# A change to a kernel

A Trainium2 kernel in raw Bass for eight cores. Each change is traced through the code before it is run; then its result is given, and at the end why.

## The inputs

From the reference program:

~~~python
D_MODEL = 4096
BATCH = 4
SEQ = 2048
DEPTH = 1
MIX_WIDTH = D_MODEL
HEAD_DIM = 128
CONV_WIDTH = MIX_WIDTH // 2
GMLP_WIDTH = MIX_WIDTH - CONV_WIDTH
CONV_GROUPS = CONV_WIDTH // HEAD_DIM
GMLP_HEADS = GMLP_WIDTH // HEAD_DIM
CONV_K = 3
CHUNK = 128
D_FF = 4 * D_MODEL
IN_PROJ_WIDTH = 3 * CONV_WIDTH + 2 * GMLP_WIDTH
EPS = 1e-5
kernel_name = "hybrid_shortconv_gmlp_block"
def setup_inputs(seed: int = 0) -> dict:
    key = jax.random.key(seed)
    ks = jax.random.split(key, 13)
    f32 = jnp.float32
    x = jax.random.normal(ks[0], (BATCH, SEQ, D_MODEL), f32)
    mix_norm_g = 1.0 + 0.02 * jax.random.normal(ks[1], (DEPTH, D_MODEL), f32)
    w_in = jax.random.normal(ks[2], (DEPTH, D_MODEL, IN_PROJ_WIDTH), f32) * D_MODEL ** -0.5
    conv_w = jax.random.normal(ks[3], (DEPTH, CONV_K, CONV_WIDTH), f32) * CONV_K ** -0.5
    spatial_w = jax.random.normal(ks[4], (DEPTH, GMLP_HEADS, CHUNK, CHUNK), f32) * (0.5 * CHUNK ** -0.5)
    spatial_b = 1.0 + 0.02 * jax.random.normal(ks[5], (DEPTH, GMLP_HEADS, CHUNK), f32)
    conv_out_norm_g = 1.0 + 0.02 * jax.random.normal(ks[6], (DEPTH, CONV_WIDTH), f32)
    gmlp_out_norm_g = 1.0 + 0.02 * jax.random.normal(ks[7], (DEPTH, GMLP_WIDTH), f32)
    w_out = jax.random.normal(ks[8], (DEPTH, MIX_WIDTH, D_MODEL), f32) * MIX_WIDTH ** -0.5
    mlp_norm_g = 1.0 + 0.02 * jax.random.normal(ks[9], (DEPTH, D_MODEL), f32)
    w_up = jax.random.normal(ks[10], (DEPTH, D_MODEL, D_FF), f32) * D_MODEL ** -0.5
    w_down = jax.random.normal(ks[11], (DEPTH, D_FF, D_MODEL), f32) * D_FF ** -0.5
    final_norm_g = 1.0 + 0.02 * jax.random.normal(ks[12], (D_MODEL,), f32)
    return {"x": x, "mix_norm_g": mix_norm_g, "w_in": w_in, "conv_w": conv_w,
            "spatial_w": spatial_w, "spatial_b": spatial_b,
            "conv_out_norm_g": conv_out_norm_g, "gmlp_out_norm_g": gmlp_out_norm_g,
            "w_out": w_out, "mlp_norm_g": mlp_norm_g, "w_up": w_up, "w_down": w_down,
            "final_norm_g": final_norm_g}
~~~

## The kernel

This version passes the check below. Parts that the changes do not touch are left out, as marked.

~~~python
import numpy as np
from contextlib import ExitStack
import concourse.bass as bass
import concourse.mybir as mybir
from concourse.bass_utils import run_bass_kernel_spmd
F32 = mybir.dt.float32
BF16 = mybir.dt.bfloat16
AF = mybir.ActivationFunctionType
ALU = mybir.AluOpType
AXX = mybir.AxisListType.X
D = 4096
TOK = 1024
HT = 512
KC = 32
CW = 2048
DFF = 16384
EPS = 1e-5
NP = 16
NRS = 17
PSZ = 7
NPAR = 177
PL = {1: 0, 2: 1, 7: 2, 5: 3, 4: 4, 3: 5, 6: 6}
Q11, Q21, Q12, Q22 = 5, 6, 3, 4
# ... lines 24 to 29 stand in the diff
def visit_list():
    v = []
    std = [(2 * j, 2 * j + 1) for j in range(NP)]
    for hp in range(8):
        v.append(("v", hp, std, CV + 2 * hp, CV + 2 * hp + 1))
        v.append(("u", hp, std, CU + 2 * hp, CU + 2 * hp + 1))
    for j in range(16):
# ... lines 37 to 44 left out
    for s in range(64):
        ps = [(s + i) % 64 for i in range(NP)]
        n = s % 16
        v.append(("dn", s, [(2 * p, 2 * p + 1) for p in ps], 2 * n, 2 * n + 1))
    return v
WMAT = {"v": "in", "u": "in", "ch": "in", "b": "in", "out": "out", "up": "up", "dn": "dn"}
# ... lines 51 to 55 left out
class Buf:
    regions = {}
    def __init__(self, name, region=None, lo=0, size=0):
        self.name = name
        self.region = region
        self.lo, self.hi = lo, lo + size
        self.w = None
        self.r = {}
        if region is not None:
            Buf.regions.setdefault(region, []).append(self)
    def over(self):
        if self.region is None:
            return [self]
        return [b for b in Buf.regions[self.region] if b.lo < self.hi and self.lo < b.hi]
# ... lines 70 to 73 left out
class Prog:
    def __init__(self, nc, es):
        Buf.regions = {}
# ... lines 77 to 83 left out
    def wait(self, eng, tok):
        if tok is None:
            return
        key = (eng, id(tok.sem))
        if self.waited.get(key, 0) >= tok.val:
# ... lines 89 to 91 left out
        self.q[eng].append(lambda e: e.wait_ge(sem, val))
    def deps(self, eng, reads, writes):
        own = self.sems["pe"] if eng == "pe" else None
        for b in reads:
            self.wait(eng, b.w)
        for b in writes:
            for o in b.over():
                if o.w is not None and o.w.sem is not own:
                    self.wait(eng, o.w)
                for t in list(o.r.values()):
                    if t.sem is not own:
                        self.wait(eng, t)
    def commit(self, tok, reads, writes):
        for b in reads:
            old = b.r.get(id(tok.sem))
# ... lines 107 to 111 left out
    def op(self, eng, fn, reads=(), writes=()):
        return self.group(eng, [fn], reads, writes)
    def group(self, eng, fns, reads=(), writes=(), cols=()):
        self.deps(eng, reads, writes)
        self.cnt[eng] += 1
        sem = self.sems[eng]
        tok = Tok(sem, self.cnt[eng])
        for f in fns[:-1]:
            self.q[eng].append(f)
        last = fns[-1]
        self.q[eng].append(lambda e: last(e).then_inc(sem, 1))
# ... lines 123 to 126 left out
    def pe(self, fns, reads=(), writes=()):
        return self.group("pe", fns, reads, writes)
    def act(self, fn, reads=(), writes=(), cols=()):
        return self.group("act", [fn], reads, writes, cols)
    def dve(self, fn, reads=(), writes=()):
        return self.group("dve", [fn], reads, writes)
    def dma(self, eng, dsem, fn, reads=(), writes=()):
        self.deps(eng, reads, writes)
        dsem.val += 16
        sem = dsem.sem
        tok = Tok(sem, dsem.val)
        self.q[eng].append(lambda e: fn(e).then_inc(sem, 16))
        self.commit(tok, reads, writes)
        return tok
def build_nc():
    nc = bass.Bass("TRN2", target_bir_lowering=False)
    dt_in = lambda n, s: nc.dram_tensor(n, s, F32, kind="ExternalInput").ap()
    V = visit_list()
    NV = len(V)
    GRP = [i for i, x in enumerate(V) if x[0] in ("out", "up", "dn") and x[1] == 0]
# ... lines 147 to 159 left out
    ident = dt_in("ident", [128, 128])
    w_cl = dt_in("w_cl", [4, 128, 4096])
    w_st = {m: dt_in("w_" + m, [n, 2, 128, 4096]) for m, n in cnt.items()}
    out = nc.dram_tensor("out", [KC, 128, TOK], F32, kind="ExternalOutput").ap()
    h_d = nc.dram_tensor("h_d", [KC, 128, TOK], F32).ap()
# ... lines 165 to 168 left out
    a_d = nc.dram_tensor("a_d", [DFF // 256, 128, 4 * HT], BF16).ap()
    with ExitStack() as es:
        sb = lambda n, s, d: es.enter_context(nc.sbuf_tensor(n, s, d))
        P = Prog(nc, es)
        newsem = lambda n: DmaSem(es.enter_context(nc.semaphore(n)))
# ... lines 174 to 176 left out
        WA = [sb("WA%d" % i, [128, 4096], BF16) for i in range(3)]
        WB = [sb("WB%d" % i, [128, 4096], BF16) for i in range(2)]
        SU = sb("SU", [128, 5 * 1024], F32)
        TT = sb("TT", [128, T_BYTES // 4], F32)
        pcol = sb("pcol", [128, NPAR], F32)
        pst = [es.enter_context(nc.psum_tensor("ps%d" % i, [128, 512], F32)) for i in range(8)]
        B_ps = [Buf("ps%d" % i) for i in range(8)]
        def view(t, reg, name, lo, n, dt=F32):
# ... lines 185 to 189 left out
        def tv(name, lo, n, dt=F32):
            assert lo + n * (4 if dt == F32 else 2) <= T_BYTES, name
            return view(TT, "T", name, lo, n, dt)
        def th(name, lo):
            ap, _ = view(TT, "T", name, lo, TOK)
            return ap, [Buf("%s_%d" % (name, h), "T", lo + h * 2048, 2048) for h in range(2)]
        SLOT = PSZ * HT * 2
        R = RR[:].bitcast(BF16).rearrange("p (s c) -> p s c", c=PSZ * HT)
        B_R = [[Buf("R%d_%d" % (s, q), "R", s * SLOT + q * HT * 2, HT * 2) for q in range(PSZ)]
               for s in range(NRS)]
# ... lines 200 to 202 left out
        BU = [B_R[u // PSZ][u % PSZ] for u in range(NRS * PSZ)]
        ident_map = [[s * PSZ + q for q in range(PSZ)] for s in range(NRS)]
        cur = {"m": ident_map}
        def remap(old):
            g = [[old[t][PL[p]] for t in range(NP)] for p, _, _ in STEPS]
# ... lines 208 to 213 left out
            m = [sorted(sm[t]) + sorted(qd[t]) for t in range(NP)]
            assert sorted(sum(m, [])) == sorted(sum([old[t] for t in range(NP)], []))
            return m + [ident_map[16]]
        FREED = {0: range(0, 4), 1: range(4, 8), 3: range(8, 10), 4: range(10, 14), 5: range(14, 16)}
        def un(t, q):
            return RU[:, cur["m"][t][q], :]
        def ub(t, q):
            return BU[cur["m"][t][q]]
        def un2(t, q):
            u0, u1 = cur["m"][t][q], cur["m"][t][q + 1]
            return RU[:, u0:u1 + 1:u1 - u0, :]
        SPO = 16 * SLOT
# ... lines 226 to 231 stand in the diff
        s_WB = [newsem("s_WB%d" % i) for i in range(2)]
        su = [view(SU, "SU", "su%d" % i, i * 4096, 2048, BF16) for i in range(5)]
        xst = [view(SU, "SU", "xst%d" % i, i * 4096, TOK) for i in range(5)]
        inv, B_inv = th("inv", 0)
        sqacc, B_sqa = th("sqacc", 4096)
        m1, B_m1 = tv("m1", 8192, HT)
# ... lines 238 to 240 left out
        WmT, B_wm = tv("WmT", 12288, 2048, BF16)
        wm3 = WmT.rearrange("p (h t) -> p h t", t=128)
# ... lines 243 to 246 left out
        spw_f, B_spwf = tv("spw_f", 17408, 2048)
# ... lines 248 to 250 left out
        idt, B_idt = spv("idt", 6144, 128, BF16)
# ... lines 252 to 259 left out
        B_hf = [Buf("hf0", "T", 16392, 2048), Buf("hf1", "T", 16392 + 2048, 2048)]
        B_hfh = Buf("hfh", "T", 16384, 8)
# ... lines 262 to 276 left out
        rr = [tv("rr%d" % i, 4096 + i * 2048, HT) for i in range(2)]
        stg2, B_stg2b = view(TT, "T", "stg2", 16384, PSZ * HT, BF16)
        B_stg2 = [Buf("stg2_%d" % q, "T", 16384 + q * HT * 2, HT * 2) for q in range(PSZ)]
        stg = [(R[:, 16, :], B_R[16]), (stg2, B_stg2)]
        sqf, B_sqf = th("sqf", 0)
        pd = [th("pd%d" % i, 12288 + i * 4096) for i in range(4)]
        invf = [(m1, B_m1), (m4, B_m4)]
        B_const = Buf("const")
        B_hd = [Buf("h_d%d" % i) for i in range(KC)]
        B_yd = [[Buf("y_d%d_%d" % (i, h)) for h in range(2)] for i in range(KC)]
        B_b0 = [[Buf("b0_%d_%d" % (i, h)) for h in range(2)] for i in range(NCL)]
        B_yp = [[Buf("yp%d_%d" % (i, q)) for q in range(4)] for i in range(NP // 2)]
        B_hp = [Buf("hp%d" % i) for i in range(NP)]
        B_ad = [Buf("a_d%d" % i) for i in range(DFF // 256)]
        g1 = pcol[:, 0:32]
        g2 = pcol[:, 32:64]
        gf = pcol[:, 64:96]
        gy = lambda k: pcol[:, 96 + k:97 + k]
        cw = lambda k, j: pcol[:, 128 + k * 16 + j:129 + k * 16 + j]
        ones = pcol[:, 176:177].to_broadcast([128, 128])
        s_x = [newsem("s_x%d" % i) for i in range(5)]
        s_misc = {n: newsem("s_" + n) for n in ("spw", "par", "xh", "idt")}
        s_bias = [newsem("s_bias%d" % i) for i in range(2)]
# ... lines 300 to 305 stand in the diff
        s_yb = newsem("s_yb")
# ... lines 307 to 312 stand in the diff
        deferred = []
        def defer(n, fn):
            deferred.append([n, fn])
        def tick():
            for it in deferred:
                it[0] -= 1
# ... lines 319 to 324 left out
        def tt(eng, o, a, b, op, reads, writes):
            return P.op(eng, lambda e: e.tensor_tensor(out=o, in0=a, in1=b, op=op), reads=reads, writes=writes)
        ADD, SUB, MUL, MAX = ALU.add, ALU.subtract, ALU.mult, ALU.max
        def act(o, i, func, reads, writes, **kw):
            P.act(lambda e: e.activation(out=o, in_=i, func=func, **kw), reads=reads, writes=writes)
        mb = {"n": 0, "one": False}
        def misc_bank():
            i = 7 if mb["one"] else 6 + mb["n"] % 2
            mb["n"] += 1
            return pst[i], B_ps[i]
        def mm1(bnk, lo, n, pairs, reads, bb, first=True, last=True):
            fns = []
            for i, (l, r) in enumerate(pairs):
                fns.append(lambda e, l=l, r=r, i=i: e.matmul(
                    bnk[:, lo:lo + n], lhsT=l, rhs=r, start=first and i == 0,
                    stop=last and i == len(pairs) - 1))
            P.pe(fns, reads=reads, writes=[bb])
        def col_sums(src, bsrc, h):
            bnk, bb = misc_bank()
            mm1(bnk, 0, HT, [(ones, src[:, h * HT:(h + 1) * HT])], [bsrc[h], B_const], bb)
            return bnk, bb
        def rms_row(src, bsrc, dst, bdst, width):
            for h in range(2):
                s = slice(h * HT, (h + 1) * HT)
                bnk, bb = col_sums(src, bsrc, h)
# ... lines 350 to 353 left out
        def sq_add(src, bsrc, tq, dst, bdst, eng="pool"):
            q, bq = tq
            act(q, src, AF.Square, [bsrc], [bq])
            tt(eng, dst, dst, q, ADD, [bq, bdst], [bdst])
        def combos1(pl3, bp):
            a = pl3[:, 5 * HT:7 * HT].rearrange("p (k t) -> p k t", t=HT)
            P.dve(lambda e: e.tensor_tensor(
                out=pl3[:, 0:2 * HT].rearrange("p (k t) -> p k t", t=HT), in0=a,
                in1=pl3[:, 4 * HT:5 * HT].unsqueeze(1).to_broadcast([128, 2, HT]), op=ADD),
                reads=[bp[5], bp[6], bp[4]], writes=[bp[0], bp[1]])
        def combos2(pl3, bp):
# ... lines 365 to 368 left out
            tt("dve", pl3[:, 3 * HT:4 * HT], pl3[:, 3 * HT:4 * HT], pl3[:, 5 * HT:6 * HT], ADD,
               [bp[3], bp[5]], [bp[3]])
        def sums_a(t):
            m = cur["m"][t]
            if max(m[1] - m[0], m[6] - m[5]) > 63:
                for q in range(2):
                    tt("dve", un(t, q), un(t, 5 + q), un(t, 4), ADD, [ub(t, 5 + q), ub(t, 4)], [ub(t, q)])
                tt("dve", un(t, 2), un(t, 4), un(t, 3), SUB, [ub(t, 3), ub(t, 4)], [ub(t, 2)])
                return
            o, a, b = un2(t, 0), un2(t, 5), un(t, 4).unsqueeze(1).to_broadcast([128, 2, HT])
            P.dve(lambda e: e.tensor_tensor(out=o, in0=a, in1=b, op=ADD),
                  reads=[ub(t, 5), ub(t, 6), ub(t, 4)], writes=[ub(t, 0), ub(t, 1)])
            tt("dve", un(t, 2), un(t, 4), un(t, 3), SUB, [ub(t, 3), ub(t, 4)], [ub(t, 2)])
        def sums_b(t):
# ... lines 383 to 389 stand in the diff
            if which == 0:
                s, t, b, sem = v % 3, WA, B_WA, s_WA
            else:
# ... lines 393 to 404 stand in the diff
            h = int(name[1])
            if v in GRP and name[0] == "b":
                return su[h][0][:, 0:n * 128], su[h][1]
            t, b = (WA[v % 3], B_WA[v % 3]) if name[0] == "a" else (WB[v % 2], B_WB[v % 2])
            return t[:, h * n * 128:(h + 1) * n * 128], b
        def gload(v, h):
            m, i = windex[v]
            n = len(V[v][2]) * 128
            a, b = su[h]
            P.dma("pool", s_gw[h], lambda e: e.dma_start(out=a[:, 0:n], in_=w_st[m][i, 1, :, h * n:(h + 1) * n]),
                  writes=[b])
        def wsum(v, i):
            if v >= NV:
                return
            n = len(V[v][2]) * 128
            x, y, sg = SUMS[i]
            (xa, xb), (ya, yb) = piece(v, x), piece(v, y)
            so, sob = piece(v, "s%d" % i)
            tt("dve", so[:, 0:n], xa, ya, ADD if sg > 0 else SUB, [xb, yb], [sob])
        def run_visit(v, slots, cons, gsz=16, halo=None, hook=None):
            n = len(V[v][2])
            bs = 3 * (v % 2)
            bk = [(pst[bs + i], B_ps[bs + i]) for i in range(3)]
            for st, (pr_, bi, src) in enumerate(STEPS):
                wt, bw = piece(v, src)
                bnk, bb = bk[bi]
                first = pr_ in (1, 5, 7, 4)
                last = pr_ in (1, 3, 2, 6)
                q = PL[pr_]
                for g0 in range(0, n, gsz):
                    g1_ = min(n, g0 + gsz)
                    fns = []
                    wr = [bb]
                    rd = [bw] + [ub(slots[j], q) for j in range(g0, g1_)]
                    for j in range(g0, g1_):
                        fns.append(lambda e, j=j, wt=wt, bnk=bnk, rhs=un(slots[j], q), first=first, last=last: e.matmul(
                            bnk[:], lhsT=wt[:, j * 128:(j + 1) * 128], rhs=rhs,
                            start=first and j == 0, stop=last and j == n - 1, skip_group_check=True))
                        if halo is not None and pr_ in halo:
                            hsrc, hb, hfirst, hlast = halo[pr_]
                            fns.append(lambda e, j=j, wt=wt, hsrc=hsrc, hb=hb, hfirst=hfirst, hlast=hlast: e.matmul(
                                pst[hb][:, 0:2], lhsT=wt[:, j * 128:(j + 1) * 128], rhs=hsrc(j),
                                start=hfirst and j == 0, stop=hlast and j == n - 1, skip_group_check=True))
                    if halo is not None and pr_ in halo:
                        wr = wr + [B_ps[halo[pr_][1]]]
                        rd = rd + [B_xhb, B_hs]
                    P.pe(fns, reads=rd, writes=wr)
                cons[st](bnk, bb)
                if hook is not None:
                    hook(st)
                if v + 1 in GRP:
                    if st in (0, 2):
                        gload(v + 1, st // 2)
                elif v + 1 == TAIL:
# ... lines 459 to 465 stand in the diff
                if st == 6 and v + 1 not in GRP:
                    wload(v + 5 if v + 3 in GRP else v + 3, 1)
                tick()
        TAIL_SUM = {0: (TAIL, 2), 2: (TAIL, 3), 3: (TAIL + 1, 2), 4: (TAIL + 1, 3)}
        def run_group(v, order, evac, after, pre):
            mb["one"] = True
            n0, n1 = len(V[v][2]), len(V[v + 1][2])
# ... lines 473 to 475 left out
            last = [max(t for t, ja, jb in order if (ja, jb)[w] is not None) for w in range(2)]
            first = [min(t for t, ja, jb in order if (ja, jb)[w] is not None) for w in range(2)]
            def mm(w, d, bi, i, t, j):
                q, nm = A[d][i]
                wt, bw = piece(v + w, nm)
                return (lambda e, a=wt[:, j * 128:(j + 1) * 128], r=un(t, q), b=pst[bi], st=t == first[w] and i == 0,
                        sp=t == last[w] and i == 1: e.matmul(b[:], lhsT=a, rhs=r, start=st, stop=sp,
                                                             skip_group_check=True)), [bw, ub(t, q)]
            for t, *js in order:
                pre(t)
                live = [x for x in jobs[:7] if js[x[0]] is not None]
                if t >= min(last):
                    for w, d, bi in live:
                        ms = [mm(w, d, bi, i, t, js[w]) for i in range(2)]
                        P.pe([m[0] for m in ms], reads=ms[0][1] + ms[1][1], writes=[B_ps[bi]])
# ... lines 491 to 506 left out
            for n_, (w, d, bi) in enumerate(jobs):
                evac(w, d, pst[bi], B_ps[bi])
                if n_ == 2:
                    wload(v + 3, 0)
                    wload(v + 3, 1)
            defer(4, lambda: (wload(v + 4, 0), wload(v + 4, 1)))
            for t, *js in order:
                if n0 == len(order) or t > 1:
                    defer(1 + t // 5, lambda t=t: sums_c(t))
            mb["one"] = False
        def base_cons(c11, c12, c21, c22):
            def s0(b, bb):
                act(m1, b[:], AF.Copy, [bb], [B_m1])
            def s1(b, bb):
                tt("dve", m1, m1, b[:], SUB, [bb, B_m1], [B_m1])
            def s3(b, bb):
                tt("dve", m1, b[:], m1, ADD, [bb, B_m1], [B_m1])
                c11(m1, B_m1)
            def s4(b, bb):
                tt("dve", m4, b[:], m1, ADD, [bb, B_m1], [B_m4])
                c12(b[:], bb)
            def s5(b, bb):
                tt("dve", m4, m4, b[:], SUB, [bb, B_m4], [B_m4])
                c21(b[:], bb)
            def s6(b, bb):
                tt("dve", m4, b[:], m4, ADD, [bb, B_m4], [B_m4])
                c22(m4, B_m4)
            return [s0, s1, s1, s3, s4, s5, s6]
        P.dma("act", s_misc["par"], lambda e: e.dma_start(out=pcol[:], in_=par), writes=[B_const])
        B_pcol = B_const
        def xload(k):
            a, b = xst[k % 5]
            P.dma("sp", s_x[k % 5], lambda e: e.dma_start(out=a, in_=xT[k]), writes=[b])
# ... lines 540 to 550 stand in the diff
        for k in range(KC):
            a, b = xst[k % 5]
            s, q = k // 2, xq(k)
            act(plane(s, q, 2), a, AF.Copy, [b, B_const], [B_R[s][q], B_R[s][q + 1]], scale=g1[:, k:k + 1])
            q_, bq = sqx[k % 4]
            if k % 4 == 3:
                tt("dve", q_, a, a, MUL, [b], [bq])
            else:
                act(q_, a, AF.Square, [b], [bq])
            tt("dve", sqacc, sqacc, q_, ADD, [bq] + B_sqa, B_sqa)
# ... lines 561 to 566 stand in the diff
                c0 = (k % 8) * 512 + (i // 2) * 128
                return e.matmul(pst[i][:], lhsT=t[:, c0:c0 + 128], rhs=plane(k // 2, xq(k) + i % 2),
                                start=k == 0, stop=k == KC - 1)
            if not last:
                P.pe([lambda e, i=i, cmm=cmm: cmm(e, i) for i in range(8)],
                     reads=[bt, B_R[s][q], B_R[s][q + 1]], writes=B_ps)
# ... lines 573 to 585 stand in the diff
                    combos2(R[:, s - 1, :], B_R[s - 1])
            if k == 12:
                P.dve(lambda e: e.tensor_tensor(
                    out=xhb.rearrange("p (c h) -> p c h", h=2), in0=xhs.rearrange("p (c h) -> p c h", h=2),
                    in1=g1.unsqueeze(2).to_broadcast([128, 32, 2]), op=MUL),
                    reads=[B_xhs, B_const], writes=[B_xhb])
                xp = xhb.rearrange("p (j r h) -> p j r h", r=2, h=2)
                P.dve(lambda e: e.tensor_tensor(out=hs.rearrange("p (j h) -> p j h", h=2), in0=xp[:, :, 0, :],
# ... lines 594 to 599 stand in the diff
            if n_ % 2 == 0:
                P.dve(lambda e, o=o, i=i: e.tensor_copy(out=o, in_=pst[i][:]), reads=[B_ps[i]], writes=[bo])
            else:
                act(o, pst[i][:], AF.Copy, [B_ps[i]], [bo])
# ... lines 604 to 610 stand in the diff
        wload(2, 1)
        def x_norm():
            rms_row(sqacc, B_sqa, inv, B_inv, D)
            bnk, bb = misc_bank()
            mm1(bnk, 0, 64, [(ones, sqh)], [B_sqh, B_const], bb)
            P.dve(lambda e: e.reduce_sum(out=invh, in_=bnk[:, 0:64].rearrange("p (c h) -> p h c", h=2), axis=AXX),
                  reads=[bb], writes=[B_invh])
            act(invh, invh, AF.Sqrt, [B_invh], [B_invh], scale=1.0 / D, bias=EPS)
            P.dve(lambda e: e.reciprocal(out=invh, in_=invh), reads=[B_invh], writes=[B_invh])
            tt("dve", invh, invh, invh, MUL, [B_invh], [B_invh])
            zero(sqacc, B_sqa)
            P.dma("sp", s_misc["spw"], lambda e: e.dma_start(
                out=spw_f.rearrange("p (h t) -> p h t", t=128), in_=sp_w), writes=[B_spwf])
            P.op("pool", lambda e: e.affine_select(
                out=spw_f.rearrange("p (h t) -> p h t", t=128),
# ... lines 626 to 632 stand in the diff
            if hd < 16:
                P.dma("sp", s_bias[hd % 2], lambda e: e.dma_start(
                    out=biasb[hd % 2][0], in_=sp_b[hd].partition_broadcast(128)), writes=[biasb[hd % 2][1]])
        defer(1, x_norm)
        hsl = lambda h: slice(h * HT, (h + 1) * HT)
        unc = {"n": 0}
        yn = {"n": 0}
        def v_unit(hd, h, src, bsrc):
# ... lines 641 to 643 left out
            tt("dve", g, src, inv[:, hsl(h)], MUL, [bsrc, B_inv[h]], [bg])
            act(c, g, AF.Gelu_apprx_tanh, [bg], [bc])
            def transp():
                tb_, tbb = misc_bank()
                fns = [lambda e, ck=ck: e.matmul(tb_[:, ck * 128:(ck + 1) * 128], lhsT=c[:, ck * 128:(ck + 1) * 128],
                                                 rhs=idt, start=True, stop=True) for ck in range(4)]
                P.pe(fns, reads=[bc, B_idt], writes=[tbb])
                o, bo = gvT[hd % 2]
                act(o[:, h * 4:h * 4 + 4, :], tb_[:].rearrange("p (c e) -> p c e", e=128), AF.Copy, [tbb], [bo])
            defer(2, transp)
        def u_unit(hd, h, src, bsrc):
            g, bg = gu[unc["n"] % 2]
            t_, bt = tb[unc["n"] % 2]
            unc["n"] += 1
            tt("dve", g, src, inv[:, hsl(h)], MUL, [bsrc, B_inv[h]], [bg])
# ... lines 659 to 661 left out
            def spat():
                sb_, sbb = misc_bank()
# ... lines 664 to 674 left out
        def y_out(k, h, t_, bt, tq):
            sem = s_ys[yn["n"] % 4]
            yn["n"] += 1
            P.dma("sp", sem, lambda e: e.dma_start(out=y_d[k, :, hsl(h)], in_=t_), reads=[bt], writes=[B_yd[k][h]])
# ... lines 679 to 689 left out
        def ch_cons(j):
            t, bt = t1[j % 2 if j >= NCL else 0]
            lo = [hf[:, 2:2 + HT], hf[:, 2 + HT:2 + TOK]]
# ... lines 693 to 721 left out
        def b_cons(j):
            def unit(n, h, src, bsrc):
                t, bt = t1[n % 2]
# ... lines 725 to 756 left out
        def norm_a1(h):
            bnk, bb = col_sums(sqacc, B_sqa, h)
            tq, bq = inva[h]
# ... lines 760 to 762 left out
        def norm_a2(h):
            tq, bq = inva[h]
# ... lines 765 to 772 left out
        def ya_norm(c):
            k, h = c // 2, c % 2
            a, b = yr[c % 11]
            iv, biv = inva[h]
# ... lines 777 to 802 left out
            def tile(self, i):
                return self.bufs[self.at(i)]
        def h_store(ring, i0, r, k):
            x, bx = ring.tile(i0 + r)
# ... lines 807 to 809 left out
        def quads(ring, i0):
            (x0, bx0), (x1, bx1) = ring.tile(i0), ring.tile(i0 + 1)
            return {11: (x0[:, hsl(0)], bx0[0]), 21: (x0[:, hsl(1)], bx0[1]),
                    12: (x1[:, hsl(0)], bx1[0]), 22: (x1[:, hsl(1)], bx1[1])}
        def out_cons(ring, i0, tiles, done, plain=False):
            X = quads(ring, i0)
            def unit(d, r, h):
                def f(src, bsrc):
                    a, ba = X[d]
# ... lines 819 to 823 left out
            us = (unit(11, 0, 0), unit(12, 1, 0), unit(21, 0, 1), unit(22, 1, 1))
            return dict(zip((11, 12, 21, 22), us)) if plain else base_cons(*us)
        def dn_plain(ring, i0, tiles):
            X = quads(ring, i0)
            def unit(d):
                a, ba = X[d]
# ... lines 830 to 838 left out
        def acc_cons(ring, i0, tiles, done, first, last):
            X = quads(ring, i0)
# ... lines 841 to 883 left out
        def pair_load(t, src, bsrc, eng="act"):
            us = cur["m"][t][3:]
            runs = []
            for i, u in enumerate(us):
                if runs and (len(runs[-1][1]) == 1 or u - runs[-1][1][-1] == runs[-1][1][1] - runs[-1][1][0]):
                    runs[-1][1].append(u)
                else:
                    runs.append((i, [u]))
            sem = s_R[t]
            P.deps(eng, bsrc, [BU[u] for u in us])
            for i, r in runs:
                step = r[1] - r[0] if len(r) > 1 else 1
                o = RU[:, r[0]:r[-1] + 1:step, :]
                i_ = src[:, i * HT:(i + len(r)) * HT].rearrange("p (u t) -> p u t", t=HT)
                sem.val += 16
                P.q[eng].append(lambda e, o=o, i_=i_: e.dma_start(out=o, in_=i_).then_inc(sem.sem, 16))
            P.commit(Tok(sem.sem, sem.val), bsrc, [BU[u] for u in us])
# ... lines 901 to 904 left out
        def up_cons(f, plain=False):
            pl3, bp = stg[f % 2]
            def unit(r, h, src, bsrc):
                x, bx = rr[h]
# ... lines 909 to 916 left out
            if plain:
                return {11: lambda x, bx: unit(0, 0, x, bx), 12: lambda x, bx: unit(1, 0, x, bx),
                        21: lambda x, bx: unit(0, 1, x, bx), 22: c22}
            return base_cons(lambda x, bx: unit(0, 0, x, bx), lambda x, bx: unit(1, 0, x, bx),
                             lambda x, bx: unit(0, 1, x, bx), c22)
        def a_load(q, eng="act"):
            pair_load(q % NRS, a_d[q % 64], [B_ad[q % 64]], eng)
        rings = {}
        def dn_done(s):
            def done(r, h, x, bx):
                if s >= 48:
                    sq_add(x, bx, rr[h], sqf[:, hsl(h)], B_sqf[h])
            return done
        def tail_sums(t):
            tt("dve", un(t, 1), un(t, 6), un(t, 4), ADD, [ub(t, 6), ub(t, 4)], [ub(t, 1)])
            sums_b(t)
        def unit_bufs(us):
            us = sorted(us)
            near, left, i = [], [], 0
            while i < len(us):
                if i + 1 < len(us) and us[i + 1] == us[i] + 1:
                    near.append((us[i], us[i + 1]))
                    i += 2
                else:
                    left.append(us[i])
                    i += 1
            RF = RR[:].rearrange("p (u t) -> p u t", t=HT // 2)
            return [(RF[:, a:b + 1:b - a, :], [BU[a], BU[b]]) for a, b in near + list(zip(left[::2], left[1::2]))]
        def flat_bufs(ap, reg, n):
            f = ap.bitcast(F32) if ap.dtype != F32 else ap
            return [(f[:, i * HT:(i + 1) * HT].rearrange("p (a t) -> p a t", a=2),
                     [Buf("%s_f%d" % (reg[0], reg[1] + i * 2048), reg[0], reg[1] + i * 2048, 2048)]) for i in range(n)]
# ... lines 949 to 954 stand in the diff
            a, b = fb[h][k]
            P.dma("sp", s_fl[h * NF + k], lambda e: e.dma_start(
                out=a, in_=h_d[k, :, hsl(h)].rearrange("p (a t) -> p a t", a=2)), reads=[B_hd[k]], writes=b)
# ... lines 958 to 964 stand in the diff
            for k in range(n0, len(fb[0])):
# ... lines 966 to 1000 stand in the diff
                    wt, bw = piece(TAIL + w, nm)
                    rd.append(bw)
                    for j in range(NP):
                        fns.append(lambda e, a=wt[:, j * 128:(j + 1) * 128], r=un(slots[w][j], q), b=pst[bi],
                                   st=i == 0 and j == 0, sp=i == len(terms) - 1 and j == NP - 1:
                                   e.matmul(b[:], lhsT=a, rhs=r, start=st, stop=sp, skip_group_check=True))
                        rd.append(ub(slots[w][j], q))
# ... lines 1008 to 1018 stand in the diff
                    tail_sums(PT[1])
# ... lines 1020 to 1028 stand in the diff
                fb[1] += flat_bufs(WB[j][:, 0:2048], ("WB%d" % j, 0), 2)
                j = (TAIL + w) % 3
                fb[1] += flat_bufs(WA[j][:, 2048:4096], ("WA%d" % j, 4096), 2)
            fb[1] += flat_bufs(SU[:, 4096:5120], ("SU", 16384), 2)
            fb[1].append(fb[0][0])
            for k in range(NF - 1):
                fin_load(1, k)
            ev = [prod(0, 0, [("a0", T2), ("s2", A22)], 21, ADD)]
            rec = fin_row(0)
            ev.append(prod(0, 1, [("b1", T2)], 22, ADD))
            ev.append(prod(0, 2, [("s3", A22)], 22, SUB))
            ev.append(prod(1, 3, [("a0", T2), ("s2", A22)], 21, ADD))
            ev.append(prod(1, 4, [("b1", T2)], 22, ADD))
            ev.append(prod(1, 5, [("s3", A22)], 22, SUB))
            ev[0]()
            sq(0, 21)
            rec()
            ks = list(range(NF, KC)) + list(range(NF))
            for k in ks[:12]:
                fin_out(0, k)
            ev[1]()
            ev[2]()
            sq(0, 22)
            for k in ks[12:18]:
                fin_out(0, k)
            ev[3]()
# ... lines 1055 to 1070 stand in the diff
        nxt = {}
        H_ORD = [k for s in range(64) for k in (2 * (s % 16), 2 * (s % 16) + 1)]
        def handover(load):
            m = remap(cur["m"])
            def f(st):
                old, cur["m"] = cur["m"], m
                for t in FREED.get(st, ()):
                    load(t)
                cur["m"] = old
            nxt["m"] = m
            return f
        def start_group(v, kind):
            cur["m"] = nxt["m"]
            (n1, n2), (n3, n4) = V[v][3:5], V[v + 1][3:5]
            order = [(t, t, t) for t in range(NP)]
            if kind == "out":
# ... lines 1087 to 1144 left out
        for v, (kind, i, kp, n1, n2) in enumerate(V):
# ... lines 1146 to 1162 left out
            elif kind == "ch":
                if i == 0:
                    flush()
                    for h in range(2):
                        tt("dve", inv[:, hsl(h)], inv[:, hsl(h)], inv[:, hsl(h)], MUL, [B_inv[h]], [B_inv[h]])
# ... lines 1168 to 1170 left out
            elif kind == "b":
                cons = b_cons(i)
            elif kind == "out":
                cons = out_cons(rings["x"], 2 * i, (n1, n2), out_done(i))
            elif kind == "up":
                cons = up_cons(i)
            else:
                if i == 48:
                    zero(sqf, B_sqf)
                slots = [(i + t) % NRS for t in range(NP)]
                cons = acc_cons(rings["h"], 2 * i, (n1, n2), dn_done(i), i < 16, i >= 48)
            if kind in ("ch", "b") and (kind, i) != ("ch", 0):
# ... lines 1183 to 1186 left out
            if v + 1 in GRP:
                if kind == "b":
                    hook = handover(lambda t: pair_load(t, yp_d[t], B_yp[t], "sp") if t < 8 else None)
                elif kind == "out":
                    hook = handover(lambda t: pair_load(t, hp_d[t], [B_hp[t]], "sp") if t < NP - 1 else None)
                else:
                    hook = handover(lambda t: a_load(t, "sp"))
            if kind == "dn" and i + NRS - 1 < 79:
                if v + 1 == TAIL:
                    defer(6, lambda i=i: tail_sums((i + NRS - 1) % NRS))
                    hook = tail_hook
# ... lines 1198 to 1204 stand in the diff
        with nc.Block() as block:
            @block.sync
            def _(e):
                for f in P.q["sp"]:
                    f(e)
            @block.gpsimd
# ... lines 1211 to 1226 left out
def tile_weights(w_in, w_out, w_up, w_down):
    mats = {"in": w_in, "out": w_out, "up": w_up, "dn": w_down}
    t4 = {m: w.reshape(w.shape[0] // 128, 128, w.shape[1] // 128, 128) for m, w in mats.items()}
    parts = {m: [] for m in mats}
    for kind, _, kp, n1, n2 in visit_list():
        m = WMAT[kind]
# ... lines 1233 to 1239 left out
    cl = w_in[:, CB * 128:CB * 128 + 512].reshape(4, 8, 128, 512).transpose(0, 2, 1, 3)
# ... lines 1241 to 1246 left out
    Bn, S, Dm = x.shape
# ... lines 1248 to 1272 left out
~~~

## The check

Each version is built for the chip and then run in the instruction-level simulator with its race detector on. The run must end, and the outputs must be finite and agree with the reference within bounds. A version can fail by a data race, a semaphore race, a deadlock, NaN or inf, wrong values, a read of memory that it has not written, or a refusal by the build. The simulator fills memory that was never written with NaN and refuses most reads of bytes that still belong to an earlier tile.

## Change 1, to the kernel above

~~~diff
--- before.py
+++ after.py
@@ -24,6 +24,7 @@
 STEPS = [(1, 0, "s0"), (5, 1, "a1"), (7, 2, "s1"), (4, 0, "s2"), (3, 1, "s3"), (2, 0, "a0"), (6, 2, "s4")]
 SUMS = [("a0", "a1", 1), ("b0", "a1", 1), ("b0", "a0", -1), ("b1", "a1", -1), ("a0", "b1", 1)]
 SUM_AT = {0: (0,), 2: (1,), 3: (2,), 4: (3,), 6: (4,)}
+SUM_FIRST = {4: (2, 3, 4), 5: (0,), 6: (1,)}
 SUM_LATE = {4: (0, 1), 5: (2, 3), 6: (4,)}
 CB, CC, CH, CU, CV = 0, 16, 32, 48, 64
 NCL = 4
@@ -226,6 +227,8 @@
         def spv(name, lo, n, dt=F32):
             assert lo + n * (4 if dt == F32 else 2) <= SLOT, name
             return view(RR, "R", name, SPO + lo, n, dt)
+        def view_of(t, reg, lo, n):
+            return t[:, lo:lo + n], Buf("%s_%d" % (reg, lo), reg, lo * 2, n * 2)
         B_WA = [Buf("WA%d" % i, "WA%d" % i, 0, 8192) for i in range(3)]
         B_WB = [Buf("WB%d" % i, "WB%d" % i, 0, 8192) for i in range(2)]
         s_WA = [newsem("s_WA%d" % i) for i in range(3)]
@@ -300,6 +303,7 @@
         s_ys = [newsem("s_ys%d" % i) for i in range(4)]
         s_b0s = [newsem("s_b0s%d" % i) for i in range(8)]
         s_b0 = newsem("s_b0")
+        s_clq = [newsem("s_clq%d" % i) for i in range(4)]
         s_pl = [newsem("s_pl%d" % i) for i in range(6)]
         s_ps = [newsem("s_ps%d" % i) for i in range(6)]
         s_st = [newsem("s_st%d" % i) for i in range(2)]
@@ -307,6 +311,7 @@
         s_yo = [newsem("s_yo%d" % i) for i in range(2)]
         s_yr = [newsem("s_yr%d" % i) for i in range(11)]
         s_gw = [newsem("s_gw%d" % i) for i in range(2)]
+        s_x63 = [newsem("s_x63%d" % i) for i in range(4)]
         s_R = [newsem("s_R%d" % i) for i in range(NRS)]
         s_fl = [newsem("s_fl%d" % i) for i in range(56)]
         s_o = [newsem("s_o%d" % i) for i in range(8)]
@@ -383,7 +388,7 @@
             tt("dve", un(t, 3), un(t, 3), un(t, 5), ADD, [ub(t, 3), ub(t, 5)], [ub(t, 3)])
         def sums_c(t):
             tt("dve", un(t, 6), un(t, 6), un(t, 5), SUB, [ub(t, 6), ub(t, 5)], [ub(t, 6)])
-        def wload(v, which):
+        def wload(v, which, reads=()):
             if v >= NV:
                 return
             m, i = windex[v]
@@ -393,12 +398,14 @@
                 s, t, b, sem = v % 2, WB, B_WB, s_WB
             n = len(V[v][2])
             P.dma("pool", sem[s], lambda e: e.dma_start(out=t[s][:, 0:n * 256], in_=w_st[m][i, which, :, 0:n * 256]),
-                  writes=[b[s]])
+                  reads=list(reads), writes=[b[s]])
         def piece(v, name):
             n = len(V[v][2])
             if v >= TAIL and name[0] == "s":
                 i = int(name[1]) - 2 + 2 * (v - TAIL)
                 return su[i][0], su[i][1]
+            if v == 0 and name[0] == "s":
+                return su[(int(name[1]) + 2) % 5]
             if name[0] == "s":
                 a, b = su[int(name[1])]
                 return a, b
@@ -459,7 +466,7 @@
                     if st in TAIL_SUM:
                         wsum(*TAIL_SUM[st])
                 else:
-                    for i in (SUM_LATE if v - 2 in GRP else SUM_AT).get(st, ()):
+                    for i in (SUM_FIRST if v == 0 else SUM_LATE if v - 2 in GRP else SUM_AT).get(st, ()):
                         wsum(v + 1, i)
                 if st == 5:
                     wload(v + 3, 0)
@@ -540,11 +547,17 @@
         for k in range(5):
             xload(k)
         P.dma("act", s_misc["xh"], lambda e: e.dma_start(out=xhs, in_=xh), writes=[B_xhs])
-        cl = [(WB[0], B_WB[0], s_WB[0]), (WA[0], B_WA[0], s_WA[0]), (WA[1], B_WA[1], s_WA[1]),
+        cl = [(WB[1], B_WB[1], s_WB[1]), (WA[0], B_WA[0], s_WA[0]), (WA[1], B_WA[1], s_WA[1]),
               (WA[2], B_WA[2], s_WA[2])]
-        for i, (t, b, s) in enumerate(cl):
-            P.dma("pool", s, lambda e, t=t, i=i: e.dma_start(out=t[:], in_=w_cl[i]), writes=[b])
-        P.dma("pool", s_misc["idt"], lambda e: e.dma_start(out=idt, in_=ident), writes=[B_idt])
+        clq = [view_of(WB[1], "WB1", q * 1024, 1024) for q in range(4)]
+        def cl_load(i, reads=()):
+            t, b, s = cl[i]
+            P.dma("pool", s, lambda e: e.dma_start(out=t[:], in_=w_cl[i]), reads=list(reads), writes=[b])
+        for q in range(4):
+            a, b = clq[q]
+            P.dma("pool", s_clq[q], lambda e, a=a, q=q: e.dma_start(out=a, in_=w_cl[0, :, q * 1024:(q + 1) * 1024]),
+                  writes=[b])
+        cl_load(1)
         zero(sqacc, B_sqa)
         def xq(k):
             return Q12 if k % 2 else Q11
@@ -561,6 +574,12 @@
             if k + 5 < KC:
                 xload(k + 5)
             t, bt, _ = cl[k // 8]
+            if k < 8:
+                bt = clq[k // 2][1]
+            if k in (3, 9):
+                cl_load(2 + k // 9, [B_R[s][q]])
+            if k == 12:
+                P.dma("pool", s_misc["idt"], lambda e: e.dma_start(out=idt, in_=ident), writes=[B_idt])
             order = [0, 1, 2, 6, 7, 3, 4, 5]
             fns, last = [], k == KC - 1
             def cmm(e, i, k=k, t=t):
@@ -573,13 +592,12 @@
             else:
                 for i in order:
                     P.pe([lambda e, i=i, cmm=cmm: cmm(e, i)], reads=[bt, B_R[s][q], B_R[s][q + 1]], writes=[B_ps[i]])
-            if k == 8:
-                wload(0, 1)
-                wload(1, 1)
-            if k == 16:
-                wload(0, 0)
-            if k == 24:
-                wload(1, 0)
+            if k == 13:
+                wload(0, 1, [B_R[s][q]])
+            if k == 18:
+                wload(0, 0, [B_R[s][q]])
+            if last:
+                wsum(0, 0)
             if k % 2:
                 combos1(R[:, s, :], B_R[s])
                 if s >= 1:
@@ -594,6 +612,8 @@
                                                 in1=xp[:, :, 1, :], op=ADD), reads=[B_xhb], writes=[B_hs])
                 tt("dve", sqh, xhs, xhs, MUL, [B_xhs], [B_sqh])
         combos2(R[:, NP - 1, :], B_R[NP - 1])
+        wload(1, 0)
+        wload(1, 1)
         wload(2, 0)
         for n_, i in enumerate([0, 1, 2, 6, 7, 3, 4, 5]):
             o, bo = bst[n_]
@@ -604,7 +624,7 @@
             P.dma("sp", s_b0s[n_], lambda e, o=o, i=i: e.dma_start(
                 out=b0_d[i // 2, :, (i % 2) * HT:(i % 2 + 1) * HT], in_=o), reads=[bo], writes=[B_b0[i // 2][i % 2]])
             if n_ == 2:
-                for i_ in range(3):
+                for i_ in range(1, 3):
                     wsum(0, i_)
         for i_ in range(3, 5):
             wsum(0, i_)
@@ -626,7 +646,7 @@
                 in_=spw_f.rearrange("p (h t) -> p h t", t=128),
                 pattern=[[0, 16], [1, 128]], compare_op=ALU.is_ge,
                 fill=0.0, base=0, channel_multiplier=-1), reads=[B_spwf], writes=[B_spwf])
-            P.dve(lambda e: e.tensor_copy(out=WmT, in_=spw_f), reads=[B_spwf], writes=[B_wm])
+            act(WmT, spw_f, AF.Copy, [B_spwf], [B_wm])
             for hd in range(2):
                 bias_load(hd)
         def bias_load(hd):
@@ -949,6 +969,8 @@
         def role(qs, ts):
             return [cur["m"][t][q] for t in ts for q in qs]
         fb = {0: [], 1: []}
+        x63 = {}
+        XF = []
         NF = KC - 4
         PT = (62 + NP - 1) % NRS, (63 + NP - 1) % NRS
         def fin_load(h, k):
@@ -958,7 +980,25 @@
         def tail_hook(st):
             n0 = len(fb[0])
             if st == 2:
-                fb[0] += unit_bufs(role((0, 2), range(NRS)))
+                us = role((0, 2), range(NRS))
+                p78 = us[:4]
+                cur["late"] = [u for q, u in enumerate(cur["m"][PT[1]]) if q not in (0, 2)]
+                old = cur["m"][PT[1]]
+                a, b, c, d = sorted(p78)
+                cur["m"] = [x for x in cur["m"]]
+                cur["new"] = [old[0], d, old[2], a, b, c, d]
+                sv = cur["m"][PT[1]]
+                cur["m"][PT[1]] = cur["new"]
+                pair_load(PT[1], a_d[78 % 64], [B_ad[78 % 64]], "sp")
+                cur["m"][PT[1]] = sv
+                ub_ = unit_bufs(us[4:])
+                for i, dd in enumerate((11, 21, 12, 22)):
+                    ap, bb = ub_[i]
+                    x63[dd] = (ap, bb)
+                    k, h = 30 + (dd % 10 == 2), dd // 10 - 1
+                    P.dma("sp", s_x63[i], lambda e, ap=ap, k=k, h=h: e.dma_start(
+                        out=ap, in_=h_d[k, :, hsl(h)].rearrange("p (a t) -> p a t", a=2)), reads=[B_hd[k]], writes=bb)
+                fb[0] += ub_[4:]
             elif st == 5:
                 j = (TAIL - 1) % 3
                 fb[0] += flat_bufs(WA[j][:], ("WA%d" % j, 0), 4)
@@ -966,35 +1006,48 @@
                 fin_load(0, k)
         def fin_row(h):
             o, bo = invf[h]
-            bnk, bb = col_sums(sqf, B_sqf, h)
+            if h:
+                bnk, bb = misc_bank()
+                mm1(bnk, 0, HT, [(ones, sqf[:, hsl(h)]), (ones, rr[h][0])], [B_sqf[h], rr[h][1], B_const], bb)
+            else:
+                bnk, bb = col_sums(sqf, B_sqf, h)
             act(o, bnk[:], AF.Sqrt, [bb], [bo], scale=1.0 / D, bias=EPS)
             return lambda: P.dve(lambda e: e.reciprocal(out=o, in_=o), reads=[bo], writes=[bo])
         fo = {"n": 0}
-        def fin_out(h, k):
+        def fin_out(h, k, eng="dve", q_eng="act"):
             if k < NF:
                 a, b = fb[h][k]
             else:
-                x, bx = rings["h"].tile(2 * (62 + (k - NF) // 2) + k % 2)
-                a, b = x[:, hsl(h)].rearrange("p (a t) -> p a t", a=2), [bx[h]]
+                a, b = XF[(k - NF) // 2][10 * (h + 1) + 1 + k % 2]
             iv = invf[h][0].rearrange("p (a t) -> p a t", a=2)
-            P.dve(lambda e: e.scalar_tensor_tensor(out=a, in0=a, scalar=gf[:, k:k + 1], in1=iv, op0=MUL, op1=MUL),
-                  reads=b + [B_const, invf[h][1]], writes=b)
+            if eng == "pool":
+                tt("pool", a, a, iv, MUL, b + [invf[h][1]], b)
+            else:
+                P.dve(lambda e: e.scalar_tensor_tensor(out=a, in0=a, scalar=gf[:, k:k + 1], in1=iv, op0=MUL, op1=MUL),
+                      reads=b + [B_const, invf[h][1]], writes=b)
             q = s_o[0] if (h, k) == (0, 0) else s_o[1 + fo["n"] % 7]
             fo["n"] += 1
-            P.dma("act", q, lambda e: e.dma_start(out=out[k, :, hsl(h)].rearrange("p (a t) -> p a t", a=2), in_=a),
+            P.dma(q_eng, q, lambda e: e.dma_start(out=out[k, :, hsl(h)].rearrange("p (a t) -> p a t", a=2), in_=a),
                   reads=b)
         def run_tail():
             flush()
-            fb[0] += unit_bufs(role((6,), [t for t in range(NRS) if t not in PT]))
-            n0 = NF - 7
+            cur["m"][PT[1]] = cur["new"]
+            n0 = len(fb[0])
+            fb[0] += unit_bufs(role((6,), [t for t in range(NRS) if t not in PT]) + cur["late"])
+            for r in range(2):
+                x, bx = rings["h"].tile(2 * 61 + r)
+                fb[0] += [(x[:, hsl(h)].rearrange("p (a t) -> p a t", a=2), [bx[h]]) for h in range(2)]
+            del fb[0][NF:]
             for k in range(n0, NF):
                 fin_load(0, k)
-            X = [quads(rings["h"], 2 * s_) for s_ in (62, 63)]
+            v3 = lambda ap: ap.rearrange("p (a t) -> p a t", a=2)
+            q62 = quads(rings["h"], 2 * 62)
+            X = XF[:] = [{d: (v3(a), [b]) for d, (a, b) in q62.items()}, x63]
             slots = [[(s_ + t) % NRS for t in range(NP)] for s_ in (62, 63)]
             def conv(w):
                 a, ba = X[w][22]
                 for s_, op in ((11, ADD), (12, ADD), (21, SUB)):
-                    tt("dve", a, a, X[w][s_][0], op, [ba, X[w][s_][1]], [ba])
+                    tt("dve", a, a, X[w][s_][0], op, ba + X[w][s_][1], ba)
             def prod(w, bi, terms, d, op):
                 fns, rd = [], []
                 for i, (nm, q) in enumerate(terms):
@@ -1008,11 +1061,17 @@
                 P.pe(fns, reads=rd, writes=[B_ps[bi]])
                 def f():
                     a, ba = X[w][d]
-                    tt("dve", a, a, pst[bi][:], op, [ba, B_ps[bi]], [ba])
+                    tt("dve", a, a, v3(pst[bi][:]), op, ba + [B_ps[bi]], ba)
                 return f
-            def sq(w, d):
+            def sq(w, d, eng="pool", acc=True):
                 h = d // 10 - 1
-                sq_add(*X[w][d], rr[h], sqf[:, hsl(h)], B_sqf[h])
+                (q, bq), (a, ba) = rr[h], X[w][d]
+                if eng == "act":
+                    act(v3(q), a, AF.Square, ba, [bq])
+                else:
+                    tt(eng, v3(q), a, a, MUL, ba, [bq])
+                if acc:
+                    tt("pool", sqf[:, hsl(h)], sqf[:, hsl(h)], q, ADD, [bq, B_sqf[h]], [B_sqf[h]])
             S5, A11, T2, A22 = 3, 5, 1, 4
             for w in range(2):
                 if w:
@@ -1020,9 +1079,9 @@
                 conv(w)
                 prod(w, 3 * w, [("b0", S5)], 11, ADD)()
                 prod(w, 3 * w + 1, [("s2", A11)], 11, SUB)()
-                sq(w, 11)
+                sq(w, 11, "act")
                 prod(w, 3 * w + 2, [("s3", A11), ("a1", S5)], 12, ADD)()
-                sq(w, 12)
+                sq(w, 12, "act")
             fb[1] += unit_bufs(role((S5, A11), range(NRS)))
             for w in range(2):
                 j = (TAIL + w) % 2
@@ -1055,16 +1114,25 @@
             sq(1, 21)
             for k in ks[18:24]:
                 fin_out(0, k)
+            pk = ks[4:14]
+            for k in pk:
+                a, b = fb[1][k]
+                act(a, a, AF.Copy, b + [B_const], b, scale=gf[:, k:k + 1])
+            for k in ks[24:28]:
+                fin_out(0, k, "dve", "sp")
             ev[4]()
             ev[5]()
-            sq(1, 22)
+            sq(1, 22, "dve", False)
             rec = fin_row(1)
-            for k in ks[24:]:
-                fin_out(0, k)
+            for k in ks[28:]:
+                fin_out(0, k, "dve", "sp")
             fin_load(1, NF - 1)
             rec()
-            for k in ks:
-                fin_out(1, k)
+            vk = [k for k in ks if k not in pk]
+            for i, k in enumerate(vk):
+                fin_out(1, k, "dve", "act")
+                if i % 2 and i // 2 < len(pk):
+                    fin_out(1, pk[i // 2], "pool", "sp")
         idr = list(range(NP))
         nop = lambda t: None
         nyb = 0
@@ -1198,7 +1266,7 @@
                 else:
                     defer(6, lambda i=i: pair_sums((i + NRS - 1) % NRS))
             run_visit(v, slots, cons, gsz, halo, hook)
-            if kind == "dn" and i + NRS < 79:
+            if kind == "dn" and i + NRS < 78:
                 a_load(i + NRS)
         for q in s_o:
             P.wait("sp", Tok(q.sem, q.val))
~~~

### Trace

1. Hunks in order.
 - `SUM_FIRST`: order of weight sums made during visit 0.
 - `view_of`: bf16 column views of a tile, with byte ranges.
 - `s_clq` (4) and `s_x63` (4): new DMA semaphores.
 - `wload`: gains `reads`. `piece`: visit 0 sums map to `su[(i+2)%5]`.
 - Prologue: `cl[0]` moves from WB[0] to WB[1] in four quarters; other loads are spread over k = 3, 9, 12, 13, 18; `wsum(0,0)` comes at k = 31; `wload(1,*)` follows the loop.
 - `WmT` cast moves from DVE to ACT.
 - `tail_hook`: pair 78 goes to four freed units, h tiles of visit 63 go to `x63`, and `fb[0]` is rebuilt.
 - `fin_row`, `fin_out`, `run_tail`: list buffers, 3-D views, squares on several engines, output on POOL/SP.
 - `a_load` bound becomes `< 78`.

2. Quarters of WB[1]. `view_of(WB[1], "WB1", q * 1024, 1024)` covers bytes 2048q to 2048q+2048. Visit k < 8 reads columns (k%8)*512 to +512: k=0,1 lie in quarter 0, k=7 reads 3584..4095 in quarter 3, and `bt = clq[k // 2][1]` names it. Writer and reader share the name, so `self.wait(eng, b.w)` finds the token. Does the later `wload(1, 1)` see those reads? It writes `B_WB[1]`, range 0..8192 of region "WB1"; `for o in b.over()` collects all four quarters with their readers. Closed.

3. Remaining prologue loads. k=3 gives `2 + 3//9` = 2 and k=9 gives 3; they fill WA[1] (needed at k=16) and WA[2] (k=24), and nothing held either before. `wload(0,1)` at k=13 fills WB[0], now untouched by `cl`. `wload(0,0)` at k=18 overwrites WA[0], read by k=8..15, all emitted before. `wload(1,0)` overwrites WA[1] after k=23; `wload(2,0)` overwrites WA[2] after k=31. The extra `reads` add a DMA token to B_R units, so `combos2` of slot 1 waits for the WA[1] load. Could that be a cycle? That load waits only on an ACT copy already emitted. Every wait names an earlier emitted operation, so none forms.

4. `idt` at k=12 is still emitted before its first reader, `transp`, which lists `B_idt`.

5. Rotated sums. Visit 0: s0→su2, s1→su3, s2→su4, s3→su0, s4→su1. `xst` shares these bytes; k=27,28,29,30,31 used xst 2,3,4,0,1 last. `wsum(0,0)` at k=31 writes su2, and `over()` makes it wait for the readers of xst2. No x load follows. The placement of `bst` is in a left-out line; nothing printed puts it in SU.
 Visit 0 reads su2 at step 0, su3 at step 2, su4 at step 3, su0 at step 4, su1 at step 6. `SUM_FIRST` writes su2,3,4 after step 4, su0 after step 5 and su1 after step 6. Each overwrite follows its reader. Is WB[1] still visit 1's at step 6? `wload(v + 3, 1)` for weights 3 also targets WB[1], but stands below the `wsum` loop. Closed. Visit 1 then reads `su[i]` unrotated, as written.

6. `act(WmT, spw_f, AF.Copy, ...)`: SBUF to SBUF, fp32 to bf16, legal for ScalarE, with both buffers listed.

7. Pair 78. PT = (77%17, 78%17) = (9, 10). Slot 10 holds pair 61, which visit 61 still reads. `p78 = us[:4]` takes planes 0 and 2 of slots 0 and 1. By hook st==2, steps 0 (q0), 1 (q3) and 2 (q2) are emitted, so planes 0 and 2 are consumed; later steps read q4,q5,q1,q6. The swapped map is restored (`cur["m"][PT[1]] = sv`), so steps 3..6 find pair 61. `pair_load` writes a,b,c,d as q3..q6 and waits on the units' PE readers. Unequal gaps just make more runs, and the token carries the total, so the wait is for the full count. Pair 61's increments on s_R[10] were seen before PE read plane 0, hence before this SP load.
 The old `a_load(78)` is dropped: i=61 gives 78 < 78 false; i=60 still loads 77.

8. `cur["new"]` makes q1 and q6 both d. Does that destroy a needed operand? `tail_sums`: un1 = un6 + un4 becomes d = d + b, elementwise at identical addresses. `sums_b` then adds q5 into q3. Products use q3, q5, q1, q4 only, so q6 is dead. Slot 10 first enters at w=1 (63..78), and `tail_sums(PT[1])` precedes those products; w=0 uses 62..77 without slot 10.

9. `x63`. dd 11,21,12,22 load (k,h) = (30,0),(30,1),(31,0),(31,1), matching `quads` for tile n=15. `fin_out` key `10*(h+1)+1+k%2` agrees. Their units are plane 0/2 units outside p78. The deferred sums for pair 77 touch only planes 1,3,4,5,6 of slot 9. `B_hd[k]` orders the DRAM read after the last store.

10. Counts. Hook st2: 34-4 = 30 units, 15 pairs, 4 to x63, 11 to `fb[0]`. st5 adds 4: 15. Tail: 15 plane-6 units + 5 `late` = 20, 10 pairs: 25; plus 4 half tiles of visit 61 = 29, cut to 28 = NF. Loads run for 15..27. `fb[1]`: 17 + 8 + 2 + 1 = 28. Overlap? `fb[1]` takes q3,q5 with slot 10 remapped to a,c, while `late` holds the old units: disjoint. The ring's `at` and prefetch are left out; a prefetch of 126/127 into the same bytes would carry the ring's buffer names and be ordered before the fin loads.

11. Shapes. Unit views are [128,2,256]; `v3` makes PSUM, ring and `rr` match. `prod` has one PSUM input on DVE. POOL touches only SBUF, so the Trainium skill's PSUM page rule that GpSimd cannot access PSUM is kept.

12. Squares. `sq(1, 22, "dve", False)` leaves the last square in rr[1]; `fin_row(1)` sums sqf and rr[1] in one accumulation with start on the first, both listed. No other rr[1] write intervenes. All h=0 squares precede `fin_row(0)`.

13. Output. pk = ks[4:14] = k 0..9: ACT multiplies by gf, POOL by iv, once each. vk has 22 entries and its 11 odd positions cover all 10 pk. s_o[1..7] are shared by ACT and SP DMAs. Is a partial count waited on? The Trainium skill's DMA page warns of two DMAs in flight on one semaphore. The only intermediate reuse is fb[0][0], whose store has s_o[0] alone; all others are waited for at their totals at the end. Closed.

14. Semaphores: the printed ones plus 8 come to about 155 against the 256 on the core, of which some are reserved; the few left-out lists are unlikely to fill the rest.

15. No fault was found. The riskiest access is pair 78's load into units of slots 0 and 1 during visit 61. It is closed by `P.deps(eng, bsrc, [BU[u] for u in us])` and by the restored map. Residual risk is in the unseen placement of `bst` and the unseen ring code. The forecast is a pass.

Verdict before the run: it passes the check (chance of passing: 87 in 100).

### Result

The version passed the check.

## Why change 1 passed

A near version failed with a data race:

~~~text
RaceCondition: Single-core race (core 0)
READ(TT) without proper synchronization with prior op WRITE(TT) which is DVE instruction #137, but this READ is only synchronized with DVE instructions through #136.
Prior Instruction I-30226 : DVE TensorTensor out=[dt.float32@TT_set+4864:[[7176, 128], [1, 512]]] in=[dt.float32@TT_set+2560:[[7176, 128], [1, 512]], dt.float32@TT_set+512:[[7176, 128], [1, 512]]] op=AluOpType.mult  update:S[c_dve]++1
Current Instruction I-30233 : DVE TensorCopy out=[dt.bfloat16@TT_set+6144:[[14352, 128], [1, 2048]]] in=[dt.float32@TT_set+4352:[[7176, 128], [1, 2048]]]  update:S[c_dve]++1
~~~

From that version to this one:

~~~diff
--- before.py
+++ after.py
@@ -647,5 +647,5 @@
                 pattern=[[0, 16], [1, 128]], compare_op=ALU.is_ge,
                 fill=0.0, base=0, channel_multiplier=-1), reads=[B_spwf], writes=[B_spwf])
-            defer(7, lambda: P.dve(lambda e: e.tensor_copy(out=WmT, in_=spw_f), reads=[B_spwf], writes=[B_wm]))
+            act(WmT, spw_f, AF.Copy, [B_spwf], [B_wm])
             for hd in range(2):
                 bias_load(hd)
@@ -1267,5 +1267,5 @@
                     defer(6, lambda i=i: pair_sums((i + NRS - 1) % NRS))
             run_visit(v, slots, cons, gsz, halo, hook)
-            if kind == "dn" and i + NRS < 79:
+            if kind == "dn" and i + NRS < 78:
                 a_load(i + NRS)
         for q in s_o:
~~~

The fragile place is the cast of `spw_f` into `WmT`. `spw_f` is a view of TT bytes 17408 to 25599, and other views reuse them. `act(WmT, spw_f, AF.Copy, [B_spwf], [B_wm])` is emitted inside `x_norm`, which `defer(1, x_norm)` brings in at visit 0, ahead of `c11` at step 3. A later overlapping write goes through `for o in b.over()` and `for t in list(o.r.values())`, so it waits for the ACT read.

The near version had `defer(7, lambda: P.dve(...))`. The other line that differs, the bound in `if kind == "dn" and i + NRS < 78:`, changes only what follows `dn` visit 61, long after these instructions, and has no part in this message. I-30233 reads from element 4352, byte 17408. I-30226 writes 512 floats from element 4864, bytes 19456 to 21503, inside `spw_f`. Its second input starts at byte 2048, half 1 of `inv`, so it is likely the multiply into `g` in `v_unit`; the placement of `g` is left out.

The deciding rule comes from the code: reads take only `self.wait(eng, b.w)`, the named buffer's writer, while only writes consult `over()`. The late cast therefore knew of the affine select, not of the multiply. The message adds that the wait reached DVE #136, not #137. A wait alone would not have restored the overwritten part of the masked weights in `spw_f`.

The trace in hindsight. The forecast was right. No single step decided it; steps 2 to 13 closed in turn.

Step 6 covers the line where the near version broke, but tests only operand legality and "both buffers listed". It asks neither when the cast is emitted nor who reuses the bytes of `spw_f`, and listing the buffers would not have saved a late read.

The recount agrees: slots 9 and 10, 15 pairs then 25 and 29 cut to 28, and 22 entries in `vk` with 11 odd positions.

Steps 5 (`bst`), 10 (the ring) and 14 (about 155 semaphores) rested partly on left-out lines. The pass settles those doubts for the simulator only; the chip was not run.

To carry over. When a cast or copy out of a temporary view is moved or deferred in a kernel whose reads wait only on the named buffer's writer, check that it is emitted before the first write through any overlapping view.
